# A change to a kernel

A Trainium2 kernel in raw Bass. Each change is traced through the code before it is run; then its result is given, and at the end why.

## The inputs

From the reference program:

~~~python
D_MODEL = 1024
BATCH = 1
SEQ = 512
DEPTH = 2
RG_WIDTH = 1024
RG_BLOCKS = 16
RG_BLOCK_DIM = RG_WIDTH // RG_BLOCKS
CONV_WIDTH = 4
RG_C = 8.0
SB_HEADS = 8
SB_HEAD_DIM = 64
SB_WIDTH = SB_HEADS * SB_HEAD_DIM
FOX_HEADS = 8
FOX_HEAD_DIM = 64
FOX_WIDTH = FOX_HEADS * FOX_HEAD_DIM
N_BRANCHES = 3
D_FF = 2816
Q_BLOCK = 128
N_SUBLAYERS = 3
EPS = 1e-6
IN_SIZES = (RG_WIDTH, RG_WIDTH, 3 * SB_WIDTH, 3 * FOX_WIDTH, FOX_HEADS, N_BRANCHES * D_MODEL)
N_IN = sum(IN_SIZES)
kernel_name = "hybrid_rglru_stickbreak_fox_macaron_adaln"
_drawn_inputs = setup_inputs
def setup_inputs(seed: int = 0) -> dict:
    key = jax.random.key(seed)
    ks = jax.random.split(key, 32)
    f32 = jnp.float32
    L, D = DEPTH, D_MODEL
    def nrm(k, shape, fan_in, mult=1.0):
        return jax.random.normal(k, shape, f32) * (mult * fan_in ** -0.5)
    def gain(k, shape):
        return 1.0 + 0.01 * jax.random.normal(k, shape, f32)
    def small(k, shape):
        return 0.01 * jax.random.normal(k, shape, f32)
    a_c = jax.random.uniform(ks[12], (L, RG_WIDTH), f32, 0.9, 0.999)
    a = a_c ** (1.0 / RG_C)
    rg_lam = jnp.log(a) - jnp.log1p(-a)
    return {
        "x": jax.random.normal(ks[0], (BATCH, SEQ, D), f32),
        "c": jax.random.normal(ks[1], (BATCH, D), f32),
        "ffn1_norm": gain(ks[2], (L, D)),
        "ffn1_w1": nrm(ks[3], (L, D, D_FF), D),
        "ffn1_w3": nrm(ks[4], (L, D, D_FF), D),
        "ffn1_w2": nrm(ks[5], (L, D_FF, D), D_FF),
        "mix_norm": gain(ks[6], (L, D)),
        "w_in": nrm(ks[7], (L, D, N_IN), D),
        "conv_w": nrm(ks[8], (L, CONV_WIDTH, RG_WIDTH), CONV_WIDTH),
        "conv_b": small(ks[9], (L, RG_WIDTH)),
        "rg_wa": nrm(ks[10], (L, RG_BLOCKS, RG_BLOCK_DIM, RG_BLOCK_DIM), RG_BLOCK_DIM),
        "rg_ba": small(ks[11], (L, RG_WIDTH)),
        "rg_wx": nrm(ks[13], (L, RG_BLOCKS, RG_BLOCK_DIM, RG_BLOCK_DIM), RG_BLOCK_DIM),
        "rg_bx": small(ks[14], (L, RG_WIDTH)),
        "rg_lam": rg_lam,
        "fox_bf": jax.random.uniform(ks[15], (L, FOX_HEADS), f32, 2.0, 5.0),
        "merge_b": small(ks[16], (L, N_BRANCHES * D)),
        "w_rg": nrm(ks[17], (L, RG_WIDTH, D), RG_WIDTH),
        "w_sb": nrm(ks[18], (L, SB_WIDTH, D), SB_WIDTH),
        "w_fox": nrm(ks[19], (L, FOX_WIDTH, D), FOX_WIDTH),
        "w_o": nrm(ks[20], (L, D, D), D),
        "ffn2_norm": gain(ks[21], (L, D)),
        "ffn2_w1": nrm(ks[22], (L, D, D_FF), D),
        "ffn2_w3": nrm(ks[23], (L, D, D_FF), D),
        "ffn2_w2": nrm(ks[24], (L, D_FF, D), D_FF),
        "ada_w": nrm(ks[25], (L, D, N_SUBLAYERS * 3 * D), D, 0.1),
        "ada_b": small(ks[26], (L, N_SUBLAYERS * 3 * D)),
        "final_norm": gain(ks[27], (D,)),
        "final_ada_w": nrm(ks[28], (D, 2 * D), D, 0.1),
        "final_ada_b": small(ks[29], (2 * D,)),
    }
def setup_inputs(seed=0):
    import zlib
    import numpy as np
    out = dict(_drawn_inputs(seed))
    spreads = {}
    factors = {'ffn1_norm': 8.0,
     'mix_norm': 7.141,
     'rg_ba': 40.046,
     'rg_bx': 32.16,
     'merge_b': 25.251,
     'ffn2_norm': 27.759,
     'final_norm': 39.027,
     'final_ada_b': 4.052,
     'conv_b': 5.665}
    for name, (base, spread) in spreads.items():
        noise = np.random.default_rng([zlib.crc32(name.encode()), seed]).standard_normal(out[name].shape)
        drawn = base * np.exp(spread * noise) if base else spread * noise
        out[name] = __import__('jax').numpy.asarray(drawn.astype(out[name].dtype))
    for name, factor in factors.items():
        out[name] = (out[name] * factor).astype(out[name].dtype)
    return out
~~~

## The kernel

This version passes the check below. Parts that the changes do not touch are left out, as marked.

~~~python
from contextlib import ExitStack
import concourse.bass as bass
from concourse import mybir
F32 = mybir.dt.float32
F32R = mybir.dt.float32r
ALU = mybir.AluOpType
ACT = mybir.ActivationFunctionType
AX = mybir.AxisListType
P = 128
D = 1024
T = 512
DEPTH = 2
DFF = 2816
KD = D // P
KF = DFF // P
UB = 8
HEADS = 8
# ... lines 18 to 22 left out
FFN_UNITS = 2 * KF + KF * KD // UB
U_FFN = (0, FFN_UNITS + 88)
U_RG = FFN_UNITS
U_QKV = U_RG + 2 * KD
U_MERGE = U_QKV + 3 * PAIRS
U_WO = U_MERGE + 5 * KD
UNITS = 2 * FFN_UNITS + 88
AHEAD = 3
RAW, RING = 2, 4
assert UNITS % RING == 0 and U_WO + KD == U_FFN[1]
V_NORM1, V_NORM2, V_NORM3 = 0, 8, 16
V_ADAB = 24
V_CONVW = 96
V_CONVB, V_BA, V_BX, V_LAM = 128, 136, 144, 152
V_MERGEB = 160
V_FOXB = 184
NV = 185
SB_AT = [(0, 0), (1, 0), (2, 0), (1, 384)]
FX_AT = [(1, 384), (2, 0), (1, 0), (0, 0)]
CHUNK = [(0, 512), (512, 512), (1024, 256)]
# ... lines 43 to 48 stand in the diff
    def at(self, l, k):
        assert k + self.before > 0
        return l * self.per_layer + k + self.before
def trunk(nc, w_units, ada_w, vecs, wf, wab, c_rows, x_in, out):
    with ExitStack() as ctx:
        def sb(name, shape, dt=F32):
            return ctx.enter_context(nc.sbuf_tensor(name, shape, dt))
        def sig(name, per_layer=0, before=0):
            return Signal(ctx.enter_context(nc.semaphore(name)), per_layer, before)
        x = sb("x", [P, KD, T])
        h_hi = sb("h_hi", [P, KD, T], F32R)
        h_lo = sb("h_lo", [P, KD, T], F32R)
        raw = [sb(f"raw{i}", [P, UB, P]) for i in range(RAW)]
        w_hi = [sb(f"w_hi{i}", [P, UB, P], F32R) for i in range(RING)]
        w_lo = [sb(f"w_lo{i}", [P, UB, P], F32R) for i in range(RING)]
        c_act = sb("c_act", [P, D])
        vec = sb("vec", [P, NV])
        mod = sb("mod", [P, 72])
        nscale = sb("nscale", [P, 3, KD])
        gatec = sb("gatec", [P, KD])
        spc = sb("spc", [P, 6, KD])
        neg_sp = sb("neg_sp", [P, KD])
        pos_sp = sb("pos_sp", [P, KD])
        negmax = sb("negmax", [P, 2, TT])
        psums = sb("psums", [P, 2, TT])
        rsums = sb("rsums", [P, 2, TT])
        eps_col = sb("eps_col", [P, 1])
# ... lines 76 to 81 stand in the diff
        mask_sb = sb("mask_sb", [P, P], F32R)
        mask_fx = sb("mask_fx", [P, P], F32R)
        wf_raw = sb("wf_raw", [P, KD, HEADS])
        wf_hi = sb("wf_hi", [P, KD, HEADS], F32R)
        wf_lo = sb("wf_lo", [P, KD, HEADS], F32R)
        base = (nc.sbuf_base + 31) // 32 * 32
        ARENA = 110720
        sb("arena", [P, ARENA // 4])
        def at(name, offset, shape, dt=F32):
            size = 4
            for s in shape[1:]:
                size *= s
            assert offset + size <= ARENA, (name, offset + size)
            return nc.alloc_sbuf_tensor_at(name, shape, dt, offset=base + offset)
        g_hi = at("g_hi", 0, [P, KF, T], F32R)
        g_lo = at("g_lo", 45056, [P, KF, T], F32R)
        ada = [at(f"ada{i}", 90112 + 4096 * i, [P, D]) for i in range(2)]
        tmp = [at(f"tmp{i}", 98304 + 2048 * i, [P, T]) for i in range(4)]
# ... lines 100 to 105 stand in the diff
        yb_lo = at("yb_lo", 49152, [P, KD, T], F32R)
        xa = [at(f"xa{i}", 32768 + 2048 * i, [P, T]) for i in range(2)]
        gel = [at(f"gel{i}", 36864 + 2048 * i, [P, T]) for i in range(2)]
# ... lines 109 to 121 left out
        k_lo = at("k_lo", 71680, [P, T], F32R)
        v_hi = at("v_hi", 73728, [P, TT, 2 * P], F32R)
        v_lo = at("v_lo", 77824, [P, TT, 2 * P], F32R)
# ... lines 125 to 132 stand in the diff
        vt = at("vt", 108544, [P, T])
        mx_hi = at("mx_hi", 65536, [P, KD, T], F32R)
        mx_lo = at("mx_lo", 81920, [P, KD, T], F32R)
        sg = tmp[0:3]
        mx = tmp[3]
        bank = [ctx.enter_context(nc.psum_tensor(f"bank{i}", [P, T], F32)) for i in range(8)]
        BS = 6
        x_loaded = sig("x_loaded")
        c_loaded = sig("c_loaded")
        vec_loaded = sig("vec_loaded", 16, 16)
# ... lines 143 to 150 stand in the diff
        unit_hi = sig("unit_hi", UNITS)
        unit_lo = sig("unit_lo", UNITS)
        unit_done = sig("unit_done", UNITS)
        ada_done = sig("ada_done", 72, 16)
        mod_set = sig("mod_set", 3, 1)
        nscale_set = sig("nscale_set", 3, 1)
# ... lines 157 to 163 left out
        rstd_ready = sig("rstd_ready", 3, 1)
        xr_ready = sig("xr_ready", 24, 0)
        hf_ready = sig("hf_ready", 24, 0)
        hh_ready = sig("hh_ready", 24, 0)
        hl_ready = sig("hl_ready", 24, 0)
# ... lines 169 to 198 left out
        ya_ready = sig("ya_ready", KD)
        yah = sig("yah", KD)
        yal = sig("yal", KD)
# ... lines 202 to 208 stand in the diff
        kh = sig("kh", PAIRS)
        kl = sig("kl", PAIRS)
        vt_ready = sig("vt_ready", PAIRS)
# ... lines 212 to 216 left out
        abs_ready = sig("abs_ready", 3 * HEADS)
        exp_ready = sig("exp_ready", HEADS)
        lnp_ready = sig("lnp_ready", HEADS)
        sp_ready = sig("sp_ready", 3 * HEADS)
        sph = sig("sph", HEADS)
        spl = sig("spl", HEADS)
        suf_done = sig("suf_done", 3 * 2 * PAIRS)
        w_ready = sig("w_ready", 3 * HEADS)
        eh = sig("eh", HEADS)
        el = sig("el", HEADS)
        max_ready = sig("max_ready", TT * HEADS)
        p_ready = sig("p_ready", TT * HEADS)
        rs_ready = sig("rs_ready", HEADS)
        pn_ready = sig("pn_ready", TT * HEADS)
        ph = sig("ph", 3 * HEADS)
        pl = sig("pl", 3 * HEADS)
# ... lines 233 to 238 left out
        mxl = sig("mxl", KD)
        block = ctx.enter_context(nc.Block())
        @block.sync
        def _(sp):
            def load_unit(l, u, idx=None):
                sp.wait_ge(unit_lo.sem, unit_lo.at(l, u - RAW + 1))
# ... lines 245 to 261 stand in the diff
                    if u == 4:
                        sp.dma_start(wf_raw[:, :, :], wf[l]).then_inc(wf_loaded.sem, 16)
                    if 4 <= u < 48:
                        load_ada(l, u - 4)
                    for m in range(12):
                        if u == 49 + m * 4 // 3:
                            load_ada(l, 44 + m)
                    if u == U_RG + 4:
                        sp.wait_ge(unit_done.sem, unit_done.at(l, U_RG))
                        sp.dma_start(wab_raw[:, :, :, :], wab[l]).then_inc(wab_loaded.sem, 16)
                    if u == U_FFN[1] + 1:
                        sp.wait_ge(sg_ready.sem, sg_ready.at(l, 3 * KD))
# ... lines 274 to 288 stand in the diff
                if i:
                    gp.wait_ge(consts.sem, i)
                fn().then_inc(consts.sem, 1)
            f = tmp
            sel = lambda dst, src, op, fill, b, cm, st: nc.gpsimd.affine_select(
                out=dst, in_=src, compare_op=op, fill=fill, base=b, pattern=[[st, P]], channel_multiplier=cm)
            const(0, lambda: nc.gpsimd.memset(ident[:, :], 0.0))
            const(1, lambda: sel(ident[:, :], ident[:, :], ALU.not_equal, 1.0, 0, 1, -1))
# ... lines 297 to 302 left out
            def lo(l, u):
                gp.wait_ge(unit_hi.sem, unit_hi.at(l, u + 1))
                s = u % RING
                nc.gpsimd.tensor_tensor(w_lo[s][:, :, :], raw[u % RAW][:, :, :], w_hi[s][:, :, :].bitcast(F32),
                                        ALU.subtract).then_inc(unit_lo.sem, 1)
            def wab_lo_part(l, c):
                gp.wait_ge(wabh.sem, wabh.at(l, c + 1))
                nc.gpsimd.tensor_tensor(wab_lo[c % 2][:, :, :], wab_raw[:, c, :, :],
                                        wab_hi[c % 2][:, :, :].bitcast(F32), ALU.subtract).then_inc(wabl.sem, 1)
            with gp.Fori(0, DEPTH) as l:
                for u in range(UNITS):
                    lo(l, u)
                    if U_RG + 4 <= u < U_RG + 4 + 2 * KD and (u - U_RG) % 2 == 0:
                        wab_lo_part(l, (u - U_RG - 4) // 2)
            for u in range(AHEAD):
                lo(DEPTH, u)
        @block.scalar
        def _(act):
            A = nc.scalar.activation
            def tick(l, u):
                n = u + AHEAD
                slot = n % RAW
                act.wait_ge(raw_loaded[slot].sem, raw_loaded[slot].at(l, 16 * (n // RAW + 1)))
                if n >= RING:
                    act.wait_ge(unit_done.sem, unit_done.at(l, n - RING + 1))
                A(w_hi[n % RING][:, :, :], raw[slot][:, :, :], ACT.Copy).then_inc(unit_hi.sem, 1)
            def square(l, m, n):
                j = 8 * m + n
                if m >= 0 or n >= 2:
                    act.wait_ge(sumsq.sem, sumsq.at(l, j - 1))
# ... lines 333 to 339 stand in the diff
                act.wait_ge(ln_ready.sem, ln_ready.at(l, m + 1))
                A(rstd[:, :], rstd[:, :], ACT.Exp, scale=-0.5).then_inc(rstd_ready.sem, 1)
            def h_round(l, m, group):
                act.wait_ge(nscale_set.sem, nscale_set.at(l, m + 1))
# ... lines 344 to 349 stand in the diff
                u0 = U_FFN[s]
                for f in range(KF):
# ... lines 352 to 358 left out
                    A(tmp[f % 2][:, :], bank[2 * (f % 2)][:, :], ACT.Silu).then_inc(silu_ready.sem, 1)
# ... lines 360 to 368 left out
            def g_round(l, s, f):
                act.wait_ge(g_ready.sem, g_ready.at(l, s * KF + f + 1))
                A(g_hi[:, f, :], tmp[2 + f % 2][:, :], ACT.Copy).then_inc(gh_ready.sem, 1)
            def rg_1(l, c):
# ... lines 373 to 379 left out
                A(xs[:, 3:T + 3], bank[2 * (c % 2)][:, :], ACT.Copy).then_inc(xs_ready.sem, 1)
                if c >= 2:
                    act.wait_ge(ix_ready.sem, ix_ready.at(l, c - 1))
                A(xa[c % 2][:, :], bank[2 * (c % 2)][:, :], ACT.Identity, bias=vec[:, V_CONVB + c:V_CONVB + c + 1],
                  scale=vec[:, V_CONVW + 24 + c:V_CONVW + 25 + c]).then_inc(xa0_ready.sem, 1)
# ... lines 385 to 388 left out
                A(gel[c % 2][:, :], bank[2 * (c % 2) + 1][:, :], ACT.Gelu_apprx_tanh).then_inc(gelu_ready.sem, 1)
# ... lines 390 to 393 left out
                A(wab_hi[c % 2][:, :, :], wab_raw[:, c, :, :], ACT.Copy).then_inc(wabh.sem, 1)
            def rg_2(l, c):
# ... lines 396 to 399 left out
                A(gr[:, :], bank[4][:, :], ACT.Sigmoid, bias=vec[:, V_BA + c:V_BA + c + 1]).then_inc(r_ready.sem, 1)
                A(gi[:, :], bank[5][:, :], ACT.Sigmoid, bias=vec[:, V_BX + c:V_BX + c + 1]).then_inc(i_ready.sem, 1)
# ... lines 402 to 407 left out
                A(gt[:, :], gr[:, :], ACT.Tanh, scale=pos_sp[:, c:c + 1]).then_inc(t_ready.sem, 1)
                act.wait_ge(t_ready.sem, t_ready.at(l, c + 1))
                A(gr[:, :], gr[:, :], ACT.Exp, scale=neg_sp[:, c:c + 1]).then_inc(a_ready.sem, 1)
                act.wait_ge(s_ready.sem, s_ready.at(l, c + 1))
                A(gt[:, :], gt[:, :], ACT.Sqrt).then_inc(sqrt_ready.sem, 1)
                act.wait_ge(ya_ready.sem, ya_ready.at(l, c + 1))
                A(ya_hi[:, c, :], gel[c % 2][:, :], ACT.Copy).then_inc(yah.sem, 1)
            def q_round(l, p):
# ... lines 416 to 420 left out
                A(q_hi[:, :], bank[QKV_BANK(p, 0)][:, :], ACT.Copy, scale=HD ** -0.5).then_inc(qh.sem, 1)
            def k_round(l, p):
# ... lines 423 to 425 left out
                A(k_hi[:, :], bank[QKV_BANK(p, 1)][:, :], ACT.Copy).then_inc(kh.sem, 1)
            def v_copy(l, p):
# ... lines 428 to 434 left out
                A(vt[:, :], bank[QKV_BANK(p, 2)][:, :], ACT.Copy).then_inc(vt_ready.sem, 1)
# ... lines 436 to 445 left out
            def sb_1(l, p, e):
# ... lines 447 to 449 left out
                for c, (o, w) in enumerate(CHUNK):
                    act.wait_ge(z_done.sem, z_done.at(l, 3 * n + c + 1))
                    A(e_f[e][:, o:o + w], bank[ZB[e][c]][:, 0:w], ACT.Abs).then_inc(abs_ready.sem, 1)
                act.wait_ge(abs_ready.sem, abs_ready.at(l, 3 * n + 3))
                A(e_f[e][:, :], e_f[e][:, :], ACT.Exp, scale=-1.0).then_inc(exp_ready.sem, 1)
                act.wait_ge(exp_ready.sem, exp_ready.at(l, n + 1))
                A(e_f[e][:, :], e_f[e][:, :], ACT.Ln, bias=one_col[:, 0:1]).then_inc(lnp_ready.sem, 1)
            def sb_2(l, p, e):
                n = 2 * p + e
                for c, (o, w) in enumerate(CHUNK):
                    act.wait_ge(suf_done.sem, suf_done.at(l, 3 * n + 3))
                    A(e_f[e][:, o:o + w], bank[ZB[e][c]][:, 0:w], ACT.Exp).then_inc(w_ready.sem, 1)
            def fx_1(l, p, e):
                n = 2 * (p - 4) + e
                act.wait_ge(max_ready.sem, max_ready.at(l, TT * n + TT))
                for i in range(TT):
                    b, o = FX_AT[i]
                    A(e_f[e][:, 512 * b + o:512 * b + o + P * (i + 1)], bank[ZB[e][b]][:, o:o + P * (i + 1)], ACT.Exp,
                      bias=negmax[:, e, i:i + 1], accum_out=psums[:, e, i:i + 1]).then_inc(p_ready.sem, 1)
            def fx_2(l, p, e):
                n = 2 * (p - 4) + e
                act.wait_ge(suf_done.sem, suf_done.at(l, 6 * p + 3 * e + 3))
                for c, (o, w) in enumerate(CHUNK):
                    A(e_hi[e][:, o:o + w], bank[ZB[e][c]][:, 0:w], ACT.Copy).then_inc(ph.sem, 1)
            def y_round(l, p):
# ... lines 475 to 477 left out
                A(yb_hi[:, p, :], bank[7][:, :], ACT.Copy).then_inc(ybh.sem, 1)
            def merge(l, n):
                u = U_MERGE + 5 * n
                for g in range(3):
# ... lines 482 to 485 left out
                    A(sg[g][:, :], bank[g][:, :], ACT.Sigmoid,
                      bias=vec[:, V_MERGEB + 8 * g + n:V_MERGEB + 8 * g + n + 1]).then_inc(sg_ready.sem, 1)
# ... lines 488 to 490 left out
                A(mx_hi[:, n, :], mx[:, :], ACT.Copy).then_inc(mxh.sem, 1)
            act.wait_ge(c_loaded.sem, 16)
            A(c_act[:, :], c_act[:, :], ACT.Silu).then_inc(silu_c.sem, 1)
            act.wait_ge(consts.sem, 8)
            for dst, src in ((ident_r, ident[:, :]), (ntri_r, tmp[0][:, 128:256]), (nones_r, tmp[0][:, 0:128]),
# ... lines 496 to 504 stand in the diff
            norm(0, -1)
            with act.Fori(0, DEPTH) as l:
# ... lines 507 to 509 left out
                norm(l, 0)
                h_round(l, 0, 1)
                act.wait_ge(wf_loaded.sem, wf_loaded.at(l, 16))
                A(wf_hi[:, :, :], wf_raw[:, :, :], ACT.Copy).then_inc(wfh.sem, 1)
                act.wait_ge(sp_step.sem, sp_step.at(l, 1))
                A(spc[:, 1, :], spc[:, 0, :], ACT.Exp).then_inc(sp_exp.sem, 1)
# ... lines 516 to 519 left out
                A(fx_b[:, :], fx_a[:, :], ACT.Abs).then_inc(fx_act.sem, 1)
                act.wait_ge(fx_act.sem, fx_act.at(l, 1))
                A(fx_b[:, :], fx_b[:, :], ACT.Exp, scale=-1.0).then_inc(fx_act.sem, 1)
                act.wait_ge(fx_act.sem, fx_act.at(l, 2))
                A(fx_b[:, :], fx_b[:, :], ACT.Ln, bias=one_col[0:HEADS, 0:1]).then_inc(fx_act.sem, 1)
# ... lines 525 to 533 left out
                for p in range(PAIRS):
                    first, second = (sb_1, sb_2) if p < 4 else (fx_1, fx_2)
# ... lines 536 to 545 left out
                    else:
                        first(l, p, 1)
# ... lines 548 to 553 left out
                for n in range(KD):
                    tick(l, U_WO + n)
# ... lines 556 to 558 left out
                            square(l, 1, i)
                norm(l, 1)
                h_round(l, 1, 2)
# ... lines 562 to 567 stand in the diff
            def ada_tile(l, a):
                col = (a + 16) % 72
                dve.wait_ge(ada_loaded[a % 2].sem, ada_loaded[a % 2].at(l, 16 * (a // 2 + 1)))
                V.tensor_tensor_reduce(ada[a % 2][:, :], ada[a % 2][:, :], c_act[:, :], 1.0, 0.0, ALU.mult, ALU.add,
                                       mod[:, col:col + 1]).then_inc(ada_done.sem, 1)
            def mod_bias(l, a1, c0, c1):
                dve.wait_ge(ada_done.sem, ada_done.at(l, a1))
                V.tensor_tensor(mod[:, c0:c1], mod[:, c0:c1], vec[:, V_ADAB + c0:V_ADAB + c1],
                                ALU.add).then_inc(mod_set.sem, 1)
            def scale_col(l, k, vnorm, group):
                dve.wait_ge(mod_set.sem, mod_set.at(l, k))
                V.scalar_tensor_tensor(out=nscale[:, group, :], in0=mod[:, 24 * group + 8:24 * group + 16], scalar=1.0,
                                       in1=vec[:, vnorm:vnorm + 8], op0=ALU.add,
                                       op1=ALU.mult).then_inc(nscale_set.sem, 1)
            def gate_col(l, s, group, half):
                V.tensor_scalar(gatec[:, :], mod[:, 24 * group + 16:24 * group + 24], 1.0, half, ALU.add,
                                ALU.mult).then_inc(gate_set.sem, 1)
                dve.wait_ge(gate_set.sem, gate_set.at(l, s + 1))
            def square_lo(l, m, n):
                j = 8 * m + n
# ... lines 588 to 622 stand in the diff
            def ffn(l, s):
                u0 = U_FFN[s]
                tiles = (lambda u: [u] if u < 56 else []) if s == 0 else (
                    lambda u: [56 + u - 6] if 6 <= u < 22 else [])
                def gl(f):
                    dve.wait_ge(gh_ready.sem, gh_ready.at(l, s * KF + f + 1))
                    V.tensor_tensor(g_lo[:, f, :], tmp[2 + f % 2][:, :], g_hi[:, f, :].bitcast(F32),
                                    ALU.subtract).then_inc(gl_ready.sem, 1)
                for f in range(KF):
                    for u in (2 * f, 2 * f + 1):
                        for a in tiles(u):
                            ada_tile(l, a)
# ... lines 635 to 637 left out
                    V.tensor_tensor(tmp[2 + f % 2][:, :], tmp[f % 2][:, :], bank[2 * (f % 2) + 1][:, :],
                                    ALU.mult).then_inc(g_ready.sem, 1)
# ... lines 640 to 666 left out
            def rg_1(l, c):
                s = c % 2
                dve.wait_ge(xa0_ready.sem, xa0_ready.at(l, c + 1))
                for j in range(3):
                    if j:
                        dve.wait_ge(conv.sem, conv.at(l, 3 * c + j))
                    V.scalar_tensor_tensor(out=xa[s][:, :], in0=xs[:, j:j + T],
                                           scalar=vec[:, V_CONVW + 8 * j + c:V_CONVW + 8 * j + c + 1],
                                           in1=xa[s][:, :], op0=ALU.mult, op1=ALU.add).then_inc(conv.sem, 1)
# ... lines 676 to 680 left out
                V.tensor_tensor(xa_lo[:, :], xa[s][:, :], xa_hi[:, :].bitcast(F32), ALU.subtract).then_inc(xal.sem, 1)
            def rg_2(l, c):
                s = c % 2
                dve.wait_ge(i_ready.sem, i_ready.at(l, c + 1))
                V.tensor_tensor(gi[:, :], gi[:, :], xa[s][:, :], ALU.mult).then_inc(ix_ready.sem, 1)
                dve.wait_ge(a_ready.sem, a_ready.at(l, c + 1))
                V.tensor_tensor(asq[:, :], gr[:, :], gr[:, :], ALU.mult).then_inc(asq_ready.sem, 1)
                dve.wait_ge(asq_ready.sem, asq_ready.at(l, c + 1))
                V.scalar_tensor_tensor(out=gt[:, :], in0=asq[:, :], scalar=1.0, in1=gt[:, :], op0=ALU.add,
                                       op1=ALU.mult).then_inc(s_ready.sem, 1)
                dve.wait_ge(ix_ready.sem, ix_ready.at(l, c + 1))
                dve.wait_ge(sqrt_ready.sem, sqrt_ready.at(l, c + 1))
                V.tensor_tensor(gi[:, :], gt[:, :], gi[:, :], ALU.mult).then_inc(u_ready.sem, 1)
                dve.wait_ge(u_ready.sem, u_ready.at(l, c + 1))
                V.tensor_tensor_scan(gt[:, :], gr[:, :], gi[:, :], 0.0, ALU.mult, ALU.add).then_inc(scan_ready.sem, 1)
                dve.wait_ge(scan_ready.sem, scan_ready.at(l, c + 1))
                dve.wait_ge(gelu_ready.sem, gelu_ready.at(l, c + 1))
                V.tensor_tensor(gel[s][:, :], gel[s][:, :], gt[:, :], ALU.mult).then_inc(ya_ready.sem, 1)
                dve.wait_ge(yah.sem, yah.at(l, c + 1))
                V.tensor_tensor(ya_lo[:, c, :], gel[s][:, :], ya_hi[:, c, :].bitcast(F32),
                                ALU.subtract).then_inc(yal.sem, 1)
            def softplus_lambda(l):
# ... lines 703 to 715 left out
                step(V.tensor_tensor(spc[:, 3, :], spc[:, 2, :], spc[:, 2, :], ALU.mult))
                step(V.tensor_scalar(spc[:, 4, :], spc[:, 3, :], 1.0 / 15, None, ALU.mult))
                for d in (13, 11, 9, 7, 5, 3):
                    step(V.scalar_tensor_tensor(out=spc[:, 4, :], in0=spc[:, 4, :], scalar=1.0 / d,
                                                in1=spc[:, 3, :], op0=ALU.add, op1=ALU.mult))
                step(V.scalar_tensor_tensor(out=spc[:, 4, :], in0=spc[:, 4, :], scalar=1.0, in1=spc[:, 2, :],
                                            op0=ALU.add, op1=ALU.mult))
                step(V.tensor_scalar(spc[:, 5, :], lam, -1.0, 0.0, ALU.mult, ALU.max))
                V.scalar_tensor_tensor(out=spc[:, 0, :], in0=spc[:, 4, :], scalar=2.0, in1=spc[:, 5, :],
                                       op0=ALU.mult, op1=ALU.add).then_inc(sp_exp.sem, 1)
                dve.wait_ge(sp_exp.sem, sp_exp.at(l, 2))
                V.tensor_scalar(neg_sp[:, :], spc[:, 0, :], -8.0, None, ALU.mult).then_inc(sp_set.sem, 1)
                V.tensor_scalar(pos_sp[:, :], spc[:, 0, :], 8.0, None, ALU.mult).then_inc(sp_set.sem, 1)
            def forget_1(l):
                dve.wait_ge(foxf_done.sem, foxf_done.at(l, 1))
                b = vec[0:HEADS, V_FOXB:V_FOXB + 1]
# ... lines 732 to 746 stand in the diff
                                       in1=q_hi[:, :].bitcast(F32), op0=ALU.mult,
                                       op1=ALU.subtract).then_inc(ql.sem, 1)
            def k_rest(l, p):
                dve.wait_ge(kh.sem, kh.at(l, p + 1))
                V.tensor_tensor(k_lo[:, :], bank[QKV_BANK(p, 1)][:, :], k_hi[:, :].bitcast(F32),
                                ALU.subtract).then_inc(kl.sem, 1)
            def v_rest(l, p):
# ... lines 754 to 757 left out
                for e in range(2):
                    o = e * (P + HD)
                    i = V.tensor_tensor(v_lo[:, :, o:o + HD], src[:, :, e, :], v_hi[:, :, o:o + HD].bitcast(F32),
                                        ALU.subtract)
                i.then_inc(vl.sem, 1)
            def sb_softplus(l, p, e):
                n = 2 * p + e
                dve.wait_ge(lnp_ready.sem, lnp_ready.at(l, n + 1))
                for c, (o, w) in enumerate(CHUNK):
                    V.scalar_tensor_tensor(out=e_f[e][:, o:o + w], in0=bank[ZB[e][c]][:, 0:w], scalar=0.0,
                                           in1=e_f[e][:, o:o + w], op0=ALU.max,
                                           op1=ALU.add).then_inc(sp_ready.sem, 1)
# ... lines 770 to 772 left out
                V.tensor_tensor(e_lo[e][:, :], e_f[e][:, :], e_hi[e][:, :].bitcast(F32),
                                ALU.subtract).then_inc(spl.sem, 1)
            def sb_split(l, p, e):
# ... lines 776 to 779 left out
                V.tensor_tensor(e_lo[e][:, :], e_f[e][:, :], e_hi[e][:, :].bitcast(F32),
                                ALU.subtract).then_inc(el.sem, 1)
# ... lines 782 to 789 left out
            def fx_norm(l, p, e):
# ... lines 791 to 794 left out
                for i in range(TT):
                    b, o = FX_AT[i]
                    t = e_f[e][:, 512 * b + o:512 * b + o + P * (i + 1)]
                    V.tensor_scalar(t, t, rsums[:, e, i:i + 1], None, ALU.mult).then_inc(pn_ready.sem, 1)
            def fx_split(l, p, e):
                n = 2 * (p - 4) + e
                for c, (o, w) in enumerate(CHUNK):
                    dve.wait_ge(ph.sem, ph.at(l, 3 * n + c + 1))
                    V.tensor_tensor(e_lo[e][:, o:o + w], bank[ZB[e][c]][:, 0:w], e_hi[e][:, o:o + w].bitcast(F32),
                                    ALU.subtract).then_inc(pl.sem, 1)
            def y_rest(l, p):
                dve.wait_ge(ybh.sem, ybh.at(l, p + 1))
                V.tensor_tensor(yb_lo[:, p, :], bank[7][:, :], yb_hi[:, p, :].bitcast(F32),
                                ALU.subtract).then_inc(ybl.sem, 1)
            def merge(l, n):
                u = U_MERGE + 5 * n
                m0 = 5 * n
                if n:
                    dve.wait_ge(mxl.sem, mxl.at(l, n))
                dve.wait_ge(sg_ready.sem, sg_ready.at(l, 3 * n + 3))
                dve.wait_ge(unit_done.sem, unit_done.at(l, u + 4))
                V.tensor_tensor(mx[:, :], sg[0][:, :], bank[3][:, :], ALU.mult).then_inc(mx_step.sem, 1)
                dve.wait_ge(unit_done.sem, unit_done.at(l, u + 5))
                for g in (1, 2):
                    V.tensor_tensor(sg[g][:, :], sg[g][:, :], bank[3 + g][:, :], ALU.mult).then_inc(mx_step.sem, 1)
                dve.wait_ge(mx_step.sem, mx_step.at(l, m0 + 2))
                V.tensor_tensor(mx[:, :], mx[:, :], sg[1][:, :], ALU.add).then_inc(mx_step.sem, 1)
                dve.wait_ge(mx_step.sem, mx_step.at(l, m0 + 4))
                V.tensor_tensor(mx[:, :], mx[:, :], sg[2][:, :], ALU.add).then_inc(mx_step.sem, 1)
                dve.wait_ge(mxh.sem, mxh.at(l, n + 1))
                V.tensor_tensor(mx_lo[:, n, :], mx[:, :], mx_hi[:, n, :].bitcast(F32),
                                ALU.subtract).then_inc(mxl.sem, 1)
            V.memset(eps_col[:, :], EPS).then_inc(consts_v.sem, 1)
# ... lines 828 to 843 stand in the diff
                                ALU.subtract).then_inc(wfl.sem, 1)
                V.memset(xs[:, 0:3], 0.0).then_inc(xs_zero.sem, 1)
# ... lines 846 to 879 left out
                    merge(l, n)
                for n in range(KD):
# ... lines 882 to 890 stand in the diff
                nc.tensor.matmul(o, wh, xh, start=start, stop=False, skip_group_check=True)
                nc.tensor.matmul(o, wh, xl, start=False, stop=False, skip_group_check=True)
                return nc.tensor.matmul(o, wl, xh, start=False, stop=stop, skip_group_check=True)
            def unit(l, u, bnk, hi, lo):
                s = u % RING
                pe.wait_ge(unit_lo.sem, unit_lo.at(l, u + 1))
# ... lines 897 to 907 stand in the diff
                                k == KD - 1)
                        if k == KD - 1:
                            i.then_inc(unit_done.sem, 1)
            def sum_squares(l, m, n):
                pe.wait_ge(sql_ready.sem, sql_ready.at(l, 8 * m + n + 1))
                nc.tensor.matmul(bank[BS][:, :], ones_r[:, :], sq_hi[n % 2][:, :], start=(n == 0), stop=False,
                                 skip_group_check=True)
                nc.tensor.matmul(bank[BS][:, :], ones_r[:, :], sq_lo[n % 2][:, :], start=False, stop=(n == KD - 1),
                                 skip_group_check=True).then_inc(sumsq.sem, 1)
            def ffn(l, s):
                u0 = U_FFN[s]
                for f in range(KF):
# ... lines 920 to 926 stand in the diff
                    if j == 0:
                        pe.wait_ge(unit_lo.sem, unit_lo.at(l, u0 + 2 * KF + u + 1))
# ... lines 929 to 952 left out
            def scores(l, p, e):
# ... lines 954 to 962 left out
                if p == 4 and e == 0:
                    pe.wait_ge(ncl.sem, ncl.at(l, 1))
# ... lines 965 to 970 left out
                for i in order:
                    b, o = (SB_AT if p < 4 else FX_AT)[i]
                    begins = o == 0
                    if p < 4:
                        w = T - P * i
                        dst = bank[ZB[e][b]][:, o:o + w]
                        mm3(dst, k_hi[r, P * i:P * i + P], k_lo[r, P * i:P * i + P], q_hi[r, P * i:T],
                            q_lo[r, P * i:T], begins, False)
                        last = nc.tensor.matmul(dst[:, 0:P], ident_r[:, :], mask_sb[:, :], start=False, stop=False,
                                                skip_group_check=True)
                    else:
                        w = P * (i + 1)
                        h = n - HEADS
# ... lines 984 to 992 stand in the diff
                        last.then_inc(z_done.sem, 1)
            def suffix(l, p, e):
                pe.wait_ge(spl.sem, spl.at(l, 2 * p + e + 1))
                for i in (0, 1, 3, 2):
                    b, o = SB_AT[i]
                    for j in range(i, TT):
                        bj, oj = SB_AT[j]
                        w = T - P * j
                        dst = bank[ZB[e][b]][:, o + P * (j - i):o + P * (j - i) + w]
                        for src in (e_hi[e], e_lo[e]):
                            last = nc.tensor.matmul(dst, (ntri_r if i == j else nones_r)[:, :],
                                                    src[:, 512 * bj + oj:512 * bj + oj + w], start=False,
                                                    stop=False, skip_group_check=True)
# ... lines 1006 to 1032 left out
            def turn_v(l, p):
# ... lines 1034 to 1038 left out
                for j in range(TT):
                    i = nc.tensor.transpose(bank[7][:, P * j:P * j + P], vt[:, P * j:P * j + P], ident[:, :])
                i.then_inc(vt_done.sem, 1)
            def qkv(l, p, j):
                if p == 0:
                    pe.wait_ge((xa0_ready, gelu_ready, xa0_ready)[j].sem, (xa0_ready, gelu_ready, xa0_ready)[j].at(l, KD - (j < 2)))
# ... lines 1045 to 1056 stand in the diff
                    unit(l, U_RG + 2 * c, bank[2 * (c % 2)][:, :], h_hi, h_lo)
                    if c >= 2:
                        pe.wait_ge(gelu_ready.sem, gelu_ready.at(l, c - 1))
                    unit(l, U_RG + 2 * c + 1, bank[2 * (c % 2) + 1][:, :], h_hi, h_lo)
                    if c == 1:
                        pe.wait_ge(wfl.sem, wfl.at(l, 1))
                        for k in range(KD):
                            i = mm3(bank[7][0:HEADS, :], wf_hi[:, k, :], wf_lo[:, k, :], h_hi[:, k, :],
                                    h_lo[:, k, :], k == 0, k == KD - 1)
# ... lines 1066 to 1087 left out
                pe.wait_ge(pl.sem, pl.at(l, 3 * HEADS))
# ... lines 1089 to 1108 left out
                for n in range(0, KD, 2):
                    if n == 2:
# ... lines 1111 to 1117 stand in the diff
                sum_squares(l, 1, KD - 2)
                sum_squares(l, 1, KD - 1)
                ffn(l, 1)
ZB = [(4, 5, 6), (1, 2, 3)]
def QKV_BANK(p, j):
    return j if p == 0 else 0
def WO_BANK(n):
    return n % 4
def _layout(inputs):
# ... lines 1127 to 1131 left out
    units = np.zeros((DEPTH * UNITS + RAW, P, UB, P), np.float32)
    for l in range(DEPTH):
# ... lines 1134 to 1159 left out
    ada_w = np.concatenate([rows(g["ada_w"][l]) for l in range(DEPTH)] + [rows(g["final_ada_w"])])
# ... lines 1161 to 1196 left out
~~~

## The check

Each version is built for the chip and then run in the instruction-level simulator with its race detector on. The run must end, and the outputs must be finite and agree with the reference within bounds. A version can fail by a data race, a semaphore race, a deadlock, NaN or inf, wrong values, a read of memory that it has not written, or a refusal by the build. The simulator fills memory that was never written with NaN and refuses most reads of bytes that still belong to an earlier tile.

## Change 1, to the kernel above

~~~diff
--- before.py
+++ after.py
@@ -43,6 +43,8 @@
 NS = 1280
 INSIDE = [n for n in range(KD) if (n + 1) * KF % UB]
 TILE_ENDS = len(INSIDE)
+QUAD = 32
+G0 = 2
 class Signal:
     def __init__(self, sem, per_layer, before=0):
         self.sem, self.per_layer, self.before = sem, per_layer, before
@@ -76,6 +78,7 @@
         one_col = sb("one_col", [P, 1])
         ident = sb("ident", [P, P])
         ident_r = sb("ident_r", [P, P], F32R)
+        pick = sb("pick", [2 * QUAD, HEADS], F32R)
         ones_r = sb("ones_r", [P, P], F32R)
         nones_r = sb("nones_r", [P, P], F32R)
         ntri_r = sb("ntri_r", [P, P], F32R)
@@ -100,6 +103,8 @@
         sq_hi = [at(f"sq_hi{i}", 102400 + 2048 * i, [P, T], F32R) for i in range(2)]
         sq_lo = [at(f"sq_lo{i}", 98304 + 2048 * i, [P, T], F32R) for i in range(2)]
         rstd = at("rstd", 106496, [P, T])
+        ada0 = [at(f"ada0_{i}", 4096 * G0 * i, [P, G0, D]) for i in range(16 // G0)]
+        fin = [at(f"fin{i}", 4096 * i, [P, 2, T]) for i in range(KD // 2)]
         ya_hi = at("ya_hi", 0, [P, KD, T], F32R)
         ya_lo = at("ya_lo", 16384, [P, KD, T], F32R)
         yb_hi = at("yb_hi", 32768, [P, KD, T], F32R)
@@ -125,8 +130,7 @@
         e_f = [at(f"e_f{i}", 81920 + 10240 * i, [P, NS]) for i in range(2)]
         e_lo = [at(f"e_lo{i}", 81920 + 10240 * i, [P, NS], F32R) for i in range(2)]
         e_hi = [at(f"e_hi{i}", 87040 + 10240 * i, [P, NS], F32R) for i in range(2)]
-        nc_hi = at("nc_hi", 102400, [HEADS, T], F32R)
-        nc_lo = at("nc_lo", 104448, [HEADS, T], F32R)
+        decay = at("decay", 102400, [2 * QUAD, T], F32R)
         fx_a = at("fx_a", 98304, [HEADS, T])
         fx_b = at("fx_b", 100352, [HEADS, T])
         fx_c = at("fx_c", 106496, [HEADS, T])
@@ -143,8 +147,10 @@
         wf_loaded = sig("wf_loaded", 16)
         wab_loaded = sig("wab_loaded", 16)
         raw_loaded = [sig(f"raw_loaded{i}", 16 * UNITS // RAW) for i in range(RAW)]
-        ada_loaded = [sig(f"ada_loaded{i}", 16 * 36, 16 * 8) for i in range(2)]
-        out_stored = [sig(f"out_stored{i}") for i in range(2)]
+        ada0_loaded = [sig(f"ada0_loaded{i}") for i in range(16 // G0)]
+        ada_loaded = [sig(f"ada_loaded{i}", 16 * 36) for i in range(2)]
+        fin_ready = sig("fin_ready")
+        out_stored = sig("out_stored")
         consts = sig("consts")
         consts_v = sig("consts_v")
         silu_c = sig("silu_c")
@@ -202,7 +208,7 @@
         foxf_done = sig("foxf_done", 1)
         fx_step = sig("fx_step", 3)
         fx_act = sig("fx_act", 3)
-        nch = sig("nch", 1)
+        nch = sig("nch", 2)
         ncl = sig("ncl", 1)
         qh = sig("qh", PAIRS)
         ql = sig("ql", PAIRS)
@@ -245,17 +251,17 @@
                 idx = l * UNITS + u if idx is None else idx
                 sp.dma_start(raw[u % RAW][:, :, :], w_units[idx]).then_inc(raw_loaded[u % RAW].sem, 16)
             def load_ada(l, a):
-                if a >= -14:
-                    sp.wait_ge(ada_done.sem, ada_done.at(l, a - 1))
+                sp.wait_ge(ada_done.sem, ada_done.at(l, a - 1))
                 sp.dma_start(ada[a % 2][:, :], ada_w[l * 72 + a + 16]).then_inc(ada_loaded[a % 2].sem, 16)
             sp.dma_start(c_act[:, :], c_rows).then_inc(c_loaded.sem, 16)
             sp.dma_start(vec[:, :], vecs[0]).then_inc(vec_loaded.sem, 16)
-            for n in range(KD):
-                sp.dma_start(x[:, n, :], x_in[n]).then_inc(x_loaded.sem, 16)
-            for a in range(-16, 0):
-                load_ada(0, a)
-                if -16 + RAW > a:
-                    sp.dma_start(raw[a + 16][:, :, :], w_units[a + 16]).then_inc(raw_loaded[a + 16].sem, 16)
+            for n in range(0, KD, 2):
+                sp.dma_start(x[:, n:n + 2, :], x_in[n:n + 2].rearrange("n p t -> p n t")).then_inc(x_loaded.sem, 16)
+            for g in range(16 // G0):
+                sp.dma_start(ada0[g][:, :, :], ada_w[G0 * g:G0 * g + G0].rearrange("n p t -> p n t"))\
+                    .then_inc(ada0_loaded[g].sem, 16)
+                if 2 <= g < 2 + RAW:
+                    sp.dma_start(raw[g - 2][:, :, :], w_units[g - 2]).then_inc(raw_loaded[g - 2].sem, 16)
             with sp.Fori(0, DEPTH) as l:
                 for u in range(RAW, UNITS + RAW):
                     load_unit(l, u)
@@ -274,15 +280,15 @@
                         sp.dma_start(vec[:, :], vecs[l + 1]).then_inc(vec_loaded.sem, 16)
                     if u == U_FFN[1] + 5:
                         sp.wait_ge(unit_done.sem, unit_done.at(l, U_WO + KD))
-                    if U_FFN[1] + 6 <= u < U_FFN[1] + 22:
-                        load_ada(l, 56 + u - U_FFN[1] - 6)
+                    if U_FFN[1] + 10 <= u < U_FFN[1] + 26:
+                        load_ada(l, 56 + u - U_FFN[1] - 10)
             for u in range(RAW, AHEAD):
                 load_unit(DEPTH, u, u)
-            for n in range(KD):
-                sp.wait_ge(hf_ready.sem, 24 * DEPTH + n + 1)
-                sp.dma_start(out[n], tmp[2 + n % 2][:, :]).then_inc(out_stored[n % 2].sem, 16)
-            for s in out_stored:
-                sp.wait_ge(s.sem, 16 * KD // 2)
+            for n in range(0, KD, 2):
+                sp.wait_ge(fin_ready.sem, n + 2)
+                sp.dma_start(out[n:n + 2].rearrange("n p t -> p n t"), fin[n // 2][:, :, :])\
+                    .then_inc(out_stored.sem, 16)
+            sp.wait_ge(out_stored.sem, 16 * KD // 2)
         @block.gpsimd
         def _(gp):
             def const(i, fn):
@@ -333,7 +339,7 @@
                 A(tmp[n % 2][:, :], x[:, n, :], ACT.Square).then_inc(sq_ready.sem, 1)
                 act.wait_ge(sq_ready.sem, sq_ready.at(l, j + 1))
                 A(sq_hi[n % 2][:, :], tmp[n % 2][:, :], ACT.Copy).then_inc(sqh_ready.sem, 1)
-            def norm(l, m, final=False):
+            def norm(l, m):
                 nc.scalar.preload_act_table_set("natural_log_exp_and_others")
                 act.wait_ge(sumsq.sem, sumsq.at(l, 8 * m + 8))
                 A(rstd[:, :], bank[BS][:, :], ACT.Ln, bias=eps_col[:, 0:1], scale=1.0 / D).then_inc(ln_ready.sem, 1)
@@ -344,6 +350,11 @@
                 for k in range(KD):
                     j = 8 * (m + 1) + k
                     act.wait_ge(xr_ready.sem, xr_ready.at(l, j + 1))
+                    if k >= 2:
+                        act.wait_ge(hl_ready.sem, hl_ready.at(l, j - 1))
+                    A(tmp[2 + k % 2][:, :], tmp[k % 2][:, :], ACT.Identity,
+                      bias=mod[:, 24 * group + k:24 * group + k + 1],
+                      scale=nscale[:, group, k:k + 1]).then_inc(hf_ready.sem, 1)
                     A(h_hi[:, k, :], tmp[k % 2][:, :], ACT.Identity, bias=mod[:, 24 * group + k:24 * group + k + 1],
                       scale=nscale[:, group, k:k + 1]).then_inc(hh_ready.sem, 1)
             def ffn(l, s):
@@ -496,9 +507,11 @@
                              (ones_r, tmp[0][:, 256:384]), (mask_sb, tmp[1][:, 128:256]),
                              (mask_fx, tmp[1][:, 256:384])):
                 A(dst[:, :], src, ACT.Copy).then_inc(consts_v.sem, 1)
-            act.wait_ge(consts_v.sem, 8)
+            A(pick[0:QUAD, :], ident[0:QUAD, 0:HEADS], ACT.Copy).then_inc(consts_v.sem, 1)
+            A(pick[QUAD:2 * QUAD, :], ident[QUAD:2 * QUAD, QUAD:QUAD + HEADS], ACT.Copy).then_inc(consts_v.sem, 1)
+            act.wait_ge(consts_v.sem, 10)
             for n in range(KD):
-                act.wait_ge(x_loaded.sem, 16 * KD)
+                act.wait_ge(x_loaded.sem, 16 * KD // 2)
                 square(0, -1, n)
             for u in range(-AHEAD, 0):
                 tick(0, u)
@@ -562,6 +575,11 @@
                 nc.scalar.preload_act_table_set("silu_and_others")
                 ffn(l, 1)
                 norm(l, 2)
+            act.wait_ge(nscale_set.sem, nscale_set.at(DEPTH, 0))
+            for k in range(KD):
+                act.wait_ge(xr_ready.sem, xr_ready.at(DEPTH, k + 1))
+                A(fin[k // 2][:, k % 2, :], fin[k // 2][:, k % 2, :], ACT.Identity, bias=mod[:, k:k + 1],
+                  scale=nscale[:, 0, k:k + 1]).then_inc(fin_ready.sem, 1)
         @block.vector
         def _(dve):
             V = nc.vector
@@ -588,35 +606,20 @@
                 dve.wait_ge(sqh_ready.sem, sqh_ready.at(l, j + 1))
                 V.tensor_tensor(sq_lo[n % 2][:, :], tmp[n % 2][:, :], sq_hi[n % 2][:, :].bitcast(F32),
                                 ALU.subtract).then_inc(sql_ready.sem, 1)
-            def h_tiles(l, m, group, final=False):
+            def h_tiles(l, m):
                 dve.wait_ge(rstd_ready.sem, rstd_ready.at(l, m + 1))
-                dve.wait_ge(nscale_set.sem, nscale_set.at(l, m + 1))
                 def rest(k):
                     j = 8 * (m + 1) + k
                     dve.wait_ge(hh_ready.sem, hh_ready.at(l, j + 1))
-                    dve.wait_ge(hf_ready.sem, hf_ready.at(l, j + 1))
                     V.tensor_tensor(h_lo[:, k, :], tmp[2 + k % 2][:, :], h_hi[:, k, :].bitcast(F32),
                                     ALU.subtract).then_inc(hl_ready.sem, 1)
                 for k in range(KD):
-                    j = 8 * (m + 1) + k
                     if k >= 2:
-                        dve.wait_ge(hf_ready.sem, hf_ready.at(l, j - 1))
-                        if not final:
-                            dve.wait_ge(hh_ready.sem, hh_ready.at(l, j - 1))
+                        dve.wait_ge(hh_ready.sem, hh_ready.at(l, 8 * (m + 1) + k - 1))
                     V.tensor_tensor(tmp[k % 2][:, :], x[:, k, :], rstd[:, :], ALU.mult).then_inc(xr_ready.sem, 1)
-                    dve.wait_ge(xr_ready.sem, xr_ready.at(l, j + 1))
-                    if k >= 2:
-                        if final:
-                            dve.wait_ge(out_stored[k % 2].sem, 16 * (k // 2))
-                        else:
-                            dve.wait_ge(hl_ready.sem, hl_ready.at(l, j - 1))
-                    V.tensor_scalar(tmp[2 + k % 2][:, :], tmp[k % 2][:, :], nscale[:, group, k:k + 1],
-                                    mod[:, 24 * group + k:24 * group + k + 1], ALU.mult,
-                                    ALU.add).then_inc(hf_ready.sem, 1)
-                    if not final and k:
+                    if k:
                         rest(k - 1)
-                if not final:
-                    rest(KD - 1)
+                rest(KD - 1)
             def x_add(l, j, bnk, n):
                 V.scalar_tensor_tensor(out=x[:, n, :], in0=bnk, scalar=gatec[:, n:n + 1], in1=x[:, n, :],
                                        op0=ALU.mult, op1=ALU.add).then_inc(x_ready.sem, 1)
@@ -732,15 +735,18 @@
                 V.tensor_scalar(fx_a[:, :], bank[7][0:HEADS, :], b, None, ALU.add).then_inc(fx_step.sem, 1)
             def forget_2(l):
                 dve.wait_ge(fx_act.sem, fx_act.at(l, 1))
+                V.memset(decay[:, :].bitcast(F32), 0.0).then_inc(nch.sem, 1)
                 V.tensor_scalar(fx_a[:, :], fx_a[:, :], -1.0, 0.0, ALU.mult, ALU.max).then_inc(fx_step.sem, 1)
                 dve.wait_ge(fx_step.sem, fx_step.at(l, 2))
                 dve.wait_ge(fx_act.sem, fx_act.at(l, 3))
                 V.tensor_tensor_scan(fx_c[:, :], fx_a[:, :], fx_b[:, :], 0.0, ALU.add, ALU.add)\
                     .then_inc(fx_step.sem, 1)
                 dve.wait_ge(fx_step.sem, fx_step.at(l, 3))
-                V.tensor_copy(nc_hi[:, :], fx_c[:, :]).then_inc(nch.sem, 1)
                 dve.wait_ge(nch.sem, nch.at(l, 1))
-                V.tensor_tensor(nc_lo[:, :], fx_c[:, :], nc_hi[:, :].bitcast(F32), ALU.subtract).then_inc(ncl.sem, 1)
+                V.tensor_copy(decay[0:HEADS, :], fx_c[:, :]).then_inc(nch.sem, 1)
+                dve.wait_ge(nch.sem, nch.at(l, 2))
+                V.tensor_tensor(decay[QUAD:QUAD + HEADS, :], fx_c[:, :], decay[0:HEADS, :].bitcast(F32),
+                                ALU.subtract).then_inc(ncl.sem, 1)
             def q_rest(l, p):
                 dve.wait_ge(qh.sem, qh.at(l, p + 1))
                 V.scalar_tensor_tensor(out=q_lo[:, :], in0=bank[QKV_BANK(p, 0)][:, :], scalar=HD ** -0.5,
@@ -828,16 +834,22 @@
             V.memset(one_col[:, :], 1.0).then_inc(consts_v.sem, 1)
             dve.wait_ge(silu_c.sem, 1)
             dve.wait_ge(vec_loaded.sem, 16)
+            def ada_tile_0(a):
+                g, i = divmod(a, G0)
+                dve.wait_ge(ada0_loaded[g].sem, 16)
+                V.tensor_tensor_reduce(ada0[g][:, i, :], ada0[g][:, i, :], c_act[:, :], 1.0, 0.0, ALU.mult, ALU.add,
+                                       mod[:, a:a + 1]).then_inc(ada_done.sem, 1)
             for n in range(KD):
                 square_lo(0, -1, n)
-            for a in range(-16, 0):
-                ada_tile(0, a)
+                ada_tile_0(n)
+            for a in range(KD, 16):
+                ada_tile_0(a)
             mod_bias(0, 0, 0, 16)
             scale_col(0, 0, V_NORM1, 0)
             with dve.Fori(0, DEPTH) as l:
-                h_tiles(l, -1, 0)
+                h_tiles(l, -1)
                 ffn(l, 0)
-                h_tiles(l, 0, 1)
+                h_tiles(l, 0)
                 gate_col(l, 1, 1, 1.0)
                 dve.wait_ge(wfh.sem, wfh.at(l, 1))
                 V.tensor_tensor(wf_lo[:, :, :], wf_raw[:, :, :], wf_hi[:, :, :].bitcast(F32),
@@ -882,9 +894,11 @@
                     dve.wait_ge(unit_done.sem, unit_done.at(l, U_WO + n + 1))
                     x_add(l, 8 + n, bank[WO_BANK(n)][:, :], n)
                     square_lo(l, 1, n)
-                h_tiles(l, 1, 2)
+                h_tiles(l, 1)
                 ffn(l, 1)
-            h_tiles(DEPTH, -1, 0, final=True)
+            dve.wait_ge(rstd_ready.sem, rstd_ready.at(DEPTH, 0))
+            for k in range(KD):
+                V.tensor_tensor(fin[k // 2][:, k % 2, :], x[:, k, :], rstd[:, :], ALU.mult).then_inc(xr_ready.sem, 1)
         @block.tensor
         def _(pe):
             def mm3(o, wh, wl, xh, xl, start, stop):
@@ -897,11 +911,11 @@
                 for k in range(KD):
                     i = mm3(bnk, w_hi[s][:, k, :], w_lo[s][:, k, :], hi[:, k, :], lo[:, k, :], k == 0, k == KD - 1)
                 i.then_inc(unit_done.sem, 1)
-            def pair(l, u, b0, b1, hi, lo, ready=None):
+            def pair(l, u, b0, b1, hi, lo, ready=None, first=0):
                 pe.wait_ge(unit_lo.sem, unit_lo.at(l, u + 2))
                 for k in range(KD):
                     if ready:
-                        pe.wait_ge(ready[0].sem, ready[0].at(l, ready[1] + k + 1))
+                        pe.wait_ge(ready.sem, ready.at(l, first + k + 1))
                     for j, b in ((0, b0), (1, b1)):
                         s = (u + j) % RING
                         i = mm3(bank[b][:, :], w_hi[s][:, k, :], w_lo[s][:, k, :], hi[:, k, :], lo[:, k, :], k == 0,
@@ -920,7 +934,7 @@
                     if f >= 2:
                         pe.wait_ge(g_ready.sem, g_ready.at(l, s * KF + f - 1))
                     pair(l, u0 + 2 * f, 2 * (f % 2), 2 * (f % 2) + 1, h_hi, h_lo,
-                         (hl_ready, 16 * s) if f == 0 else None)
+                         hl_ready if f == 0 else None, 16 * s)
                 for b in range(KD * KF):
                     n, k = divmod(b, KF)
                     u, j = divmod(b, UB)
@@ -984,9 +998,8 @@
                         dst = bank[ZB[e][b]][:, o:o + w]
                         mm3(dst, q_hi[r, P * i:P * i + P], q_lo[r, P * i:P * i + P], k_hi[r, 0:w], k_lo[r, 0:w],
                             begins, False)
-                        pick = ident_r[0:HEADS, h:h + 1].to_broadcast([HEADS, P])
-                        for d in (nc_hi, nc_lo):
-                            nc.tensor.matmul(dst, pick, d[:, 0:w], start=False, stop=False, skip_group_check=True)
+                        nc.tensor.matmul(dst, pick[:, h:h + 1].to_broadcast([2 * QUAD, P]), decay[:, 0:w], start=False,
+                                         stop=False, skip_group_check=True)
                         last = nc.tensor.matmul(dst[:, P * i:w], ident_r[:, :], mask_fx[:, :], start=False,
                                                 stop=False, skip_group_check=True)
                     if (b == 0) or (b == 2) or o == 384:
@@ -1045,12 +1058,12 @@
                 else:
                     pe.wait_ge((vt_ready, ql, kl)[j].sem, (vt_ready, ql, kl)[j].at(l, p + (0 if j == 0 else 1)))
                 unit(l, U_QKV + 3 * p + j, bank[QKV_BANK(p, j)][:, :], h_hi, h_lo)
-            pe.wait_ge(consts_v.sem, 8)
+            pe.wait_ge(consts_v.sem, 10)
             for n in range(KD):
                 sum_squares(0, -1, n)
             with pe.Fori(0, DEPTH) as l:
                 ffn(l, 0)
-                pair(l, U_RG, 0, 1, h_hi, h_lo, (hl_ready, 8))
+                pair(l, U_RG, 0, 1, h_hi, h_lo, hl_ready, 8)
                 for c in range(1, KD):
                     if c >= 2:
                         pe.wait_ge(xa0_ready.sem, xa0_ready.at(l, c - 1))
@@ -1111,7 +1124,7 @@
                         pe.wait_ge(mx_step.sem, mx_step.at(l, 5 * KD))
                     if n >= 4:
                         pe.wait_ge(x_ready.sem, x_ready.at(l, 8 + n - 2))
-                    pair(l, U_WO + n, WO_BANK(n), WO_BANK(n + 1), mx_hi, mx_lo, (mxl, 0) if n == 0 else None)
+                    pair(l, U_WO + n, WO_BANK(n), WO_BANK(n + 1), mx_hi, mx_lo, mxl if n == 0 else None)
                     if n:
                         sum_squares(l, 1, n - 2)
                         sum_squares(l, 1, n - 1)
~~~

### Trace

1. The diff, hunk by hunk.
- Constants QUAD=32 and G0=2. New `pick` [64,8] F32R.
- New arena views: `ada0[0..7]` (8192 B each, bytes 0..65536) and `fin[0..3]` (4096 B each, bytes 0..16384).
- `nc_hi`/`nc_lo` become `decay` [64,T] at 102400..104448.
- Semaphores: `ada0_loaded` x8, `ada_loaded` loses its offset of 128, `fin_ready` is new, `out_stored` becomes one semaphore, and `nch` counts 2 per layer.
- SP: paired x loads, paired ada0 loads, tiles 56..71 loaded four units later, paired output stores from `fin`.
- ACT: `h_round` also writes `tmp[2 + k % 2]`. It also gets two `pick` copies, counts of 10 and 64, and a final loop on `fin`.
- DVE: `h_tiles` loses the affine step and several waits. Also changed are the zeroing of `decay`, `ada_tile_0`, and the final loop.
- PE: a new `pair` signature, one decay matmul instead of two, and a wait for 10.

2. Start-up loads. The x loads are 4 DMAs of 16, so 64. ACT waits `16 * KD // 2` = 64, the full sum, so sharing one semaphore is harmless. `2 <= g < 2 + RAW` gives g=2,3, filling raw[0] and raw[1] from w_units[0] and w_units[1], as before. Each ada0 group has its own semaphore and is waited at 16. Tile a=5 gives g=2, i=1, loaded from ada_w[4:6], so row 5 goes to mod column 5. Tile 15 gives g=7, i=1. The SBUF sides keep the partition in dim 0, and only the DRAM sides are rearranged.

3. Can `ada0` collide with `g_hi` or `g_lo`? Both lie over bytes 0..65536. The first `g_hi` write is ACT's `g_round`, after `g_ready` from DVE. DVE gets there only past `mod_bias(0, 0, 0, 16)`, which waits `ada_done.at(0, 0)` = 16, so all sixteen in-place reductions are complete. `ada` at 90112 and `tmp` at 98304 lie above.

4. `ada_loaded` counts. Tile 0 waits `at(0,16)` = 16, the first increment on slot 0, since the sixteen first tiles no longer use it. Slot 0 gets 36 loads a layer: 44+12+16 = 72 tiles over two slots. Layer 1, tile 0 waits 576+16 = 592, load number 37. `load_ada(0,0)` waits ada_done 15 and `load_ada(0,2)` waits 17, which is tile 0 consumed. The counts hold without the offset.

5. Do the later loads of tiles 56..71 deadlock? With F = U_FFN[1], DVE needs tile 56+u-6 at ffn unit u, and SP now issues it at F+u+4. For u=6 that is F+10, behind raw F+10, which waits unit_lo of F+8, hence `tick(F+5)`. That tick needs unit F+4 done, and PE's pair f=2 needs only `g_ready` of f=0. For u=7 the chain ends at `tick(F+6)` and unit F+5. For u=21 it is F+25, unit_lo F+23, `tick(F+20)`, unit F+19: pair f=9, needing g of f=7, while DVE is at f=10. In the other direction, SP at F+12 waits tile 56, which DVE takes at f=3 with raw through F+12 already issued. The first FFN has the same distance: `load_ada(l, u - 4)` at u. The exact placement of ACT's ticks is in left-out lines; the visible chain has no cycle.

6. `h_round` and `h_tiles`. Trip k=0: DVE writes tmp[0] and increments xr. ACT writes tmp[2] from it, then h_hi[0]. Trip k=1: DVE writes tmp[1], then `rest(0)` waits hh 1 and reads tmp[2]. The wait on hf is gone. Is tmp[2] complete? The hf activation is ahead of the hh activation on ACT. The Trainium skill, on PSUM's engine and sequencer instructions, says the ScalarE queue is strict FIFO and that updates attached to an engine instruction fire on its completion. The wait is moreover a semaphore wait on the later activation, so this is not a bare same-engine read.

7. Overwrites there. At k=2 DVE waits hh of tile 0 before writing tmp[0]; hf's read of tmp[0] precedes that hh. ACT waits `hl_ready.at(l, j - 1)`, with j=8(m+1)+2, which is tile 0's `rest`, before writing tmp[2]. At k=7 it waits for tile 5. DVE reaches rest(5) in its trip 6, which needs only hh 6, so there is no cycle. For k=0,1, tmp[2..3] alias `sq_hi`; ACT's `norm` waited sumsq 8m+8, so PE's reads are finished.

8. Removed DVE waits on `nscale_set` and `xr_ready`. ACT now waits both before reading, and mod precedes nscale through `scale_col`'s wait on mod_set. Does `gate_col(l, 1, 1, 1.0)` lose its protection? DVE waited hh, whose ACT instructions waited nscale_set, and that follows mod_set. The later overwrite of mod columns 0..15 also follows the hh waits.

9. `pick`. ident rows 0..31, columns 0..7 give ones at (h,h). Rows 32..63, columns 32..39 give ones at (32+h,h). `ident` is complete at consts 8. consts_v is 2+6+2 = 10, which is what ACT and PE wait for.

10. `decay`. The memset covers all 64 rows and brings nch to 2l+1. The copy into rows 0..7 waits for that and brings nch to 2l+2. The subtraction waits for it and writes rows 32..39. Its two inputs both start at partition 0, so they share a quadrant. PE waits ncl. Rows 8..31 and 40..63 are zero, so no NaN enters the K=64 contraction. The result is row h plus row 32+h, the old hi plus lo. Both matmul operands start at partition 0 with 64 rows.

11. What shares 102400..104448? e_hi[1] ends at 102400, fx_b ends at 102400, and fx_c starts at 106496. tmp[2] was last used in `h_tiles(l, 0)` on DVE. The offsets of the rg buffers and the call site of `forget_2` are left out; that stays unsettled, though `nc_hi` stood at the same bytes. Whether the builder minds a zero memset through a float32 view of an F32R tensor, the Trainium skill does not say; no printed line goes against it.

12. `fin`. It covers g_hi's bytes. DVE waits `rstd_ready.at(DEPTH, 0)` = 7, ACT's last norm, behind the last sumsq, and PE read g_hi before that in program order. ACT waits xr 49..56 and nscale_set 7. SP waits fin_ready 2, 4, 6, 8 and stores pairs. The final wait is 4*16 = 64, the full sum.

13. `pair`: `hl_ready` with first 16*s or 8, and `mxl` with first 0, give the former counts. `pick` adds 32 bytes per partition, and eight semaphores are added net; the semaphore total cannot be formed from the printed lines.

14. Weighing. No printed line leads to a fault. The riskiest new access is DVE's read of `tmp[2 + k % 2]` with only hh waited, closed by `dve.wait_ge(hh_ready.sem, hh_ready.at(l, j + 1))` on an activation queued behind the write. The remaining doubt is the unseen aliases of `decay` and the float32-view memset. The forecast is that the version passes.

Verdict before the run: it passes the check (chance of passing: 84 in 100).

### Result

The version failed with a data race.

~~~text
PsumBankConflict: PSUM bank conflict (core 0): PE WRITE(bank1) and the earlier PE WRITE(bank1) both use PSUM bank 1, partitions 0-31, and nothing orders them: the earlier instruction is PE instruction #2855 and engine PE is only synchronized with PE instructions through #2784. PSUM collision: two Tensor Engine matmuls from different row tiles (stationary operands at SBUF partitions 64 and 0, tiling mode 64x128) write the same PSUM bank quadrant (partitions 0-127 and 0-127) without ordering. The PE array runs different row tiles of one tiling mode concurrently; on trn2 this is NRT error 1004 (PSUM_COLLISION) at 4 or more fp32 columns per matmul and silently wrong sums at 1-2 columns.
Prior Instruction I-11449 :  PE Matmult out=[dt.float32@bank1_set:[[512, 128], [1, 512]]] in=[dt.float32r@k_hi_96_set+32768:[[512, 64], [1, 512]], dt.float32r@q_lo_95_set+33152:[[512, 64], [1, 128]]] start_tensor_calc=False stop_tensor_calc=False tile_size=(64, 128) tile_position=(64, 0) 
Current Instruction I-11450 :  PE Matmult out=[dt.float32@bank1_set:[[512, 128], [1, 512]]] in=[dt.float32r@decay_106_set:[[512, 64], [1, 512]], dt.float32r@pick_set+1:[[8, 64], [0, 128]]] start_tensor_calc=False stop_tensor_calc=False tile_size=(64, 128) tile_position=(0, 0) 
~~~

## Trying a fix

The earlier write #2855, I-11449, is the last product of `mm3` in `scores` for p=4, e=1, i=3: offset 33152 is 64*512+384, so `q_lo` starts at partition 64. The current I-11450 is the decay matmul, with `pick` at column h=1. Both write bank1, which is `ZB[1][0]`. `pick[:, h:h + 1].to_broadcast([2 * QUAD, P])` has 64 rows from partition 0, so the two share tiling mode 64x128 on row tiles 64 and 0 with nothing ordering them. For e=0 both use row tile 0. The old operand had 8 rows. `QUAD = 32` gives the 64 rows. A repair must take the decay contraction out of that mode. Spacing the halves by 64 makes it 128 rows, like the mask matmul, in one product and through the one constant behind `pick`, `decay` and the broadcast.

~~~diff
--- before.py
+++ after.py
@@ -44,5 +44,5 @@
 INSIDE = [n for n in range(KD) if (n + 1) * KF % UB]
 TILE_ENDS = len(INSIDE)
-QUAD = 32
+QUAD = 64
 G0 = 2
 class Signal:
~~~

The decay product becomes a full-height matmul, and `mm3` followed by a 128-row mask matmul already occurs in the p < 4 branch. Ones then stand at (h,h) and (64+h,h), the zeroing covers all 128 rows, and the low half lands at row 64. Bytes per partition and every count stay the same. The risk is a buffer from a left-out line that uses partitions 64 to 127 of bytes 102400 to 104448, or a later fault still hidden; both look unlikely. Chance of passing: 90 in 100.

The patched version passed the check.

The run confirms that nothing else in change 1 fails the check; the patched version was not run on a chip. The patch cures the fault: the decay product takes the whole array and so shares no tiling mode with the 64-row scores. It adds no wait and keeps one decay matmul per tile, giving up only the 64-row contraction. Leaving that mode is not the only repair, though the try says that one must: the decay operands could also stand on the row tile of the scores that they join, or a wait could order the two writes.

## Why change 1 failed

The rule is in the Trainium skill's PSUM page: two TensorE writes from different row tiles of one tiling mode into one bank and quadrant collide, and software has to order them. Queue order is not enough. Before the change the decay operands had 8 rows, likely a 32-row mode, so they did not share the mode of the scores. A chip is harmed: the page reports error 1004 at 4 or more fp32 columns.

The trace in hindsight. Step 10 went wrong. It noted "Both matmul operands start at partition 0 with 64 rows" and stopped there, checking the new operands against each other and the arithmetic. It did not compare their row tile with the neighbouring `mm3` on `q_hi[r, ...]`, which writes the same `dst`.

The line that sets `r` is left out, but the printed code pointed to the danger and the message confirms it. `FOX_HEAD_DIM = 64` with two heads per pair puts the odd head on rows 64–127, while `2 * QUAD` = 64 puts `decay` on rows 0–63 in the same mode.

Step 14 then said that no printed line led to a fault, ranked the `tmp[2 + k % 2]` read as the riskiest access and forecast a pass; the first and the last of these were false. The counts of steps 4 and 12 hold, and the patched version keeps those lines.

To carry over. When a change alters the contraction rows of a matmul that accumulates into a bank shared with partial-array matmuls, derive tile size and row position of each neighbour: two writes in the same mode with different row positions in one bank × quadrant can collide unless a wait or an explicit drain orders them; queue order alone does not.
